# A change to a kernel

A Trainium2 kernel in Tile for eight cores. Each change is traced through the code before it is run; then its result is given, and at the end why.

## The inputs

From the reference program:

~~~python
D_MODEL = 1024
BATCH = 1
SEQ = 512
DEPTH = 2
N_MEM = 256
EPS = 1e-6
POOL_WINDOWS = (2, 4, 8, 16)
POOL_MAX_W = max(POOL_WINDOWS)
POOL_GROUPS = len(POOL_WINDOWS)
POOL_WIDTH = D_MODEL // 2
POOL_GROUP_DIM = POOL_WIDTH // POOL_GROUPS
SGU_WIDTH = D_MODEL // 2
SGU_GROUPS = 4
SGU_GROUP_DIM = SGU_WIDTH // SGU_GROUPS
SGU_CHUNK = 128
EVEN_IN = POOL_WIDTH + 2 * SGU_WIDTH
DIL_HEADS = 8
DIL_HEAD_DIM = 64
DIL_WIDTH = DIL_HEADS * DIL_HEAD_DIM
DIL_PAIRS = ((128, 1), (512, 4), (2048, 16))
DIL_BLOCK = 128
ROPE_THETA = 500000.0
ROPE_DIM = DIL_HEAD_DIM // 4
RET_HEADS = 4
RET_HEAD_DIM = 128
RET_WIDTH = RET_HEADS * RET_HEAD_DIM
RET_CHUNK = 128
RET_THETA = 10000.0
ODD_SIZES = (DIL_WIDTH, DIL_WIDTH, DIL_WIDTH, RET_WIDTH, RET_WIDTH, RET_WIDTH, RET_WIDTH)
ODD_IN = sum(ODD_SIZES)
XATTN_HEADS = 4
XATTN_HEAD_DIM = D_MODEL // XATTN_HEADS
D_FF = -(-8 * D_MODEL // (3 * 256)) * 256
N_EVEN = (DEPTH + 1) // 2
N_ODD = DEPTH // 2
_drawn_inputs = setup_float32
def setup_float32(seed: int = 0) -> dict:
    key = jax.random.key(0)
    ks = iter(jax.random.split(key, 32))
    f32 = jnp.float32
    def normal(shape, fan_in):
        return jax.random.normal(next(ks), shape, f32) * (fan_in ** -0.5)
    def gain(shape):
        return 1.0 + 0.02 * jax.random.normal(next(ks), shape, f32)
    return {
        "x": jax.random.normal(next(ks), (BATCH, SEQ, D_MODEL), f32),
        "mem": jax.random.normal(next(ks), (BATCH, N_MEM, D_MODEL), f32),
        "even_mix_norm": gain((N_EVEN, D_MODEL)),
        "even_w_in": normal((N_EVEN, D_MODEL, EVEN_IN), D_MODEL),
        "pool_w": normal((N_EVEN, POOL_GROUPS, POOL_GROUP_DIM, POOL_GROUP_DIM), POOL_GROUP_DIM),
        "pool_scale": gain((N_EVEN, POOL_WIDTH)),
        "sgu_norm": gain((N_EVEN, SGU_WIDTH)),
        "sgu_w": normal((N_EVEN, SGU_GROUPS, SGU_CHUNK, SGU_CHUNK), SGU_CHUNK),
        "sgu_b": gain((N_EVEN, SGU_GROUPS, SGU_CHUNK)),
        "even_w_out": normal((N_EVEN, POOL_WIDTH + SGU_WIDTH, D_MODEL), POOL_WIDTH + SGU_WIDTH),
        "odd_mix_norm": gain((N_ODD, D_MODEL)),
        "odd_w_in": normal((N_ODD, D_MODEL, ODD_IN), D_MODEL),
        "odd_w_out": normal((N_ODD, DIL_WIDTH + RET_WIDTH, D_MODEL), DIL_WIDTH + RET_WIDTH),
        "xattn_norm": gain((DEPTH, D_MODEL)),
        "mem_norm": gain((DEPTH, D_MODEL)),
        "xattn_wq": normal((DEPTH, D_MODEL, D_MODEL), D_MODEL),
        "xattn_wkv": normal((DEPTH, D_MODEL, 2 * D_MODEL), D_MODEL),
        "xattn_wo": normal((DEPTH, D_MODEL, D_MODEL), D_MODEL),
        "ffn_norm": gain((DEPTH, D_MODEL)),
        "ffn_w_gate_up": normal((DEPTH, D_MODEL, 2 * D_FF), D_MODEL),
        "ffn_w_down": normal((DEPTH, D_FF, D_MODEL), D_FF),
        "final_norm": gain((D_MODEL,)),
    }
def setup_float32(seed=0):
    import zlib
    import numpy as np
    out = dict(_drawn_inputs(seed))
    spreads = {}
    factors = {'even_mix_norm': 3.057,
     'pool_scale': 4.463,
     'sgu_norm': 8.0,
     'sgu_b': 6.559,
     'odd_mix_norm': 4.555,
     'xattn_norm': 8.0,
     'mem_norm': 8.0,
     'ffn_norm': 3.24,
     'final_norm': 2.754}
    for name, (base, spread) in spreads.items():
        noise = np.random.default_rng([zlib.crc32(name.encode()), seed]).standard_normal(out[name].shape)
        drawn = base * np.exp(spread * noise) if base else spread * noise
        out[name] = __import__('jax').numpy.asarray(drawn.astype(out[name].dtype))
    for name, factor in factors.items():
        out[name] = (out[name] * factor).astype(out[name].dtype)
    return out
def setup_inputs():
    return {k: jnp.asarray(v).astype(jnp.bfloat16) for k, v in setup_float32(0).items()}
~~~

## The kernel

This version passes the check below. Parts that the changes do not touch are left out, as marked.

~~~python
import numpy as np
import concourse.bass as bass
from concourse import mybir
from concourse.replica_groups import PhysicalAddress, get_dma_mask_from_physical, logical_to_physical_core_id
F16, BF, F32 = mybir.dt.float16, mybir.dt.bfloat16, mybir.dt.float32
ACT = mybir.ActivationFunctionType
ALU = mybir.AluOpType
AX = mybir.AxisListType
RG = [list(range(8))]
EPS = 1e-6
DFF, HID = 2816, 352
HC = [(0, 128), (128, 128), (256, 96)]
PIECES = [(0, 4), (4, 6), (6, 7), (7, 8)]
GPS = [(0, 2), (2, 4), (4, 8)]
LNEXP = "natural_log_exp_and_others"
SILU = "silu_and_others"
def input_shard_spec():
    return {"ffn_w_down": (None, ("core_a", "core_b", "hbm"), None)}
def _tables():
    t = {}
    pb = np.zeros((8, 128, 3, 256), np.float32)
    for r in range(8):
# ... lines 23 to 37 left out
    C = np.ones((64, 512)); S = np.zeros((64, 512))
# ... lines 39 to 46 left out
    C = np.concatenate([np.cos(ang), np.cos(ang)]); S = np.concatenate([-np.sin(ang), np.sin(ang)])
# ... lines 48 to 53 left out
    D = []
# ... lines 55 to 68 left out
def kernel(tc, ins, outs):
    nc = tc.nc
    V, A, G, T, SP = nc.vector, nc.scalar, nc.gpsimd, nc.tensor, nc.sync
    out = outs[0]
    tabs = {k: nc.inline_tensor(np.ascontiguousarray(v), name=f"tab_{k}") for k, v in _tables().items()}
    pid = nc.sync.partition_id()
# ... lines 75 to 77 left out
    def after(b, dep):
        tc.add_manual_dep(b.ins, dep.ins.name, mybir.DependencyInfo(mybir.DependencyClass.Sync, mybir.DependencyReason.DATA), reason="throttle")
    ET = mybir.EngineType
# ... lines 81 to 89 left out
    ):
        def ps(shape, dt=F32, nm="ps"):
            return pp.tile(shape, dt, name=nm, tag="ps")
        def psq(shape, dt=F32, nm="pq"):
            return pq.tile(shape, dt, name=nm, tag="pq")
        def xchg(parts):
            with tc.collective(replica_groups=RG, shared_outs=[d for _, d, _, _ in parts], sems=len(parts)) as cc:
                for sem, (kind, d, s, pat) in zip(cc.sems, parts):
                    inc = cc.remote_dma_broadcast_einops(d, s, remote_sem=sem, **{kind: pat})
                    cc.wait_inc(sem, inc, acquire=[d])
        wz = cp.tile([128, 512], F16, name="wz")
        V.memset(wz[:], 0.0)
        scr = cp.tile([128, 8], F32, name="scr")
        def warm(n):
            pz = pw.tile([128, 512], F32, name="pw", tag="pw")
            for _ in range(n):
                T.matmul(pz[:], wz[:, 0:128], wz[:], start=True, stop=True)
        x = ins["x"]
        xb = ap.tile([128, 2, 1024], BF, name="xb", tag="hs")
        for a in range(2):
            SP.dma_start(out=xb[:, a, :], in_=x[0, bass.ds(half * 256 + a * 128, 128), :])
        I16t = cp.tile([128, 128], F16, name="I16t"); A.dma_start(out=I16t[:], in_=tabs["ident"][:, :])
        I16 = I16t[:]
        w0 = ins["even_w_in"][0]
        wv0 = ap.tile([128, 8, 512], BF, name="wv0", tag="big")
        gn0 = cp.tile([8, 128], BF, name="gn0")
        A.dma_start(out=gn0[:], in_=ins["even_mix_norm"][:, :].flatten().rearrange("(k p) -> k p", p=128))
        gn = cp.tile([64, 128], BF, name="gn")
# ... lines 118 to 120 left out
        SP.dma_start(out=wv0[:, 0:4, :], in_=w0[0:512, 1024:1536].rearrange("(k p) n -> p k n", p=128))
        xh = ap.tile([16, 1024], BF, name="xh", tag="xh")
        SP.dma_start(out=xh[:], in_=x[0, bass.ds((half * 256 + 496) % 512, 16), :])
        SP.dma_start(out=wv0[:, 4:8, :], in_=w0[512:1024, 1024:1536].rearrange("(k p) n -> p k n", p=128))
        cmask = cp.tile([128, 128], F16, name="cmask")
        SP.dma_start(out=cmask[:], in_=tabs["cmask"][:, :])
        wau = ap.tile([128, 8, 2, 128], BF, name="wau", tag="wau")
        for j in range(2):
            SP.dma_start(out=wau[:, :, j, :], in_=w0[:, bass.ds(head * 128 + j * 512, 128)].rearrange("(k p) n -> p k n", p=128))
        pband = cp.tile([128, 3, 256], F16, name="pband")
        SP.dma_start(out=pband[:], in_=tabs["pband"][bass.ds(pid, 1), :, :, :].rearrange("a p b n -> (a p) b n"))
        sgw = cp.tile([128, 128], BF, name="sgw")
        G.dma_start(out=sgw[:], in_=ins["sgu_w"][0, bass.ds(ghead, 1), :, :].rearrange("g t s -> (g t) s"))
        sgn = cp.tile([128, 128], BF, name="sgn")
        G.dma_start(out=sgn[:], in_=ins["sgu_norm"][0:1, bass.ds(ghead * 128, 128)].broadcast_to([128, 128]))
        rows = cp.tile([1, 2, 128], BF, name="rows")
        G.dma_start(out=rows[:, 0, :], in_=ins["sgu_b"][0, bass.ds(ghead, 1), :])
        G.dma_start(out=rows[:, 1, :], in_=ins["pool_scale"][0:1, bass.ds(ghead * 128, 128)])
        poolw = cp.tile([128, 128], BF, name="poolw")
        G.dma_start(out=poolw[:], in_=ins["pool_w"][0, bass.ds(ghead, 1), :, :].rearrange("g c d -> (g c) d"))
        mem = ap.tile([128, 2, 1024], BF, name="mem", tag="hax")
        def load_xw(l):
            wk = wp.tile([128, 8, 256], BF, name=f"wk{l}", tag="wk")
            wv = wp.tile([128, 8, 256], BF, name=f"wv{l}", tag="wv")
            wq = wp.tile([128, 8, 256], BF, name=f"wq{l}", tag="wq")
            wo = wp.tile([128, 2, 1024], BF, name=f"wo{l}", tag="wo")
            kv = ins["xattn_wkv"][l]
            return (wk, wv, wq, wo), [
                lambda: SP.dma_start(out=wk[:], in_=kv[:, bass.ds(head * 256, 256)].rearrange("(k p) n -> p k n", p=128)),
                lambda: SP.dma_start(out=wq[:], in_=ins["xattn_wq"][l, :, bass.ds(head * 256, 256)].rearrange("(k p) n -> p k n", p=128)),
                lambda: SP.dma_start(out=wv[:], in_=kv[:, bass.ds(head * 256 + 1024, 256)].rearrange("(k p) n -> p k n", p=128)),
                lambda: SP.dma_start(out=wo[:], in_=ins["xattn_wo"][l, bass.ds(head * 256, 256), :].rearrange("(d p) n -> p d n", p=128))]
        def load_ffn(l):
            gu = wp.tile([128, 8, 2, HID], BF, name=f"gu{l}", tag="gu")
            dn = wp.tile([128, 3, 1024], BF, name=f"dn{l}", tag="dn")
            d = []
            for i in range(2):
                for j in range(2):
                    d.append(lambda i=i, j=j: SP.dma_start(out=gu[:, i * 4:i * 4 + 4, j, :], in_=ins["ffn_w_gate_up"][l, i * 512:(i + 1) * 512, bass.ds(pid * HID + j * DFF, HID)].rearrange("(k p) n -> p k n", p=128)))
            d.append(lambda: SP.dma_start(out=dn[:, 0:2, :], in_=ins["ffn_w_down"][l, 0:256, :].rearrange("(a p) n -> p a n", p=128)))
            d.append(lambda: SP.dma_start(out=dn[0:96, 2, :], in_=ins["ffn_w_down"][l, 256:352, :]))
            return (gu, dn), d
        def run(ds, dep=None):
            for d in ds:
                b = d()
                if dep is not None:
                    after(b, dep)
        xw0, xw0d = load_xw(0)
        run(xw0d[0:1])
        wout0 = wp.tile([128, 2, 1024], BF, name="wout0")
        for j in range(2):
            SP.dma_start(out=wout0[:, j, :], in_=ins["even_w_out"][0, bass.ds(head * 128 + j * 512, 128), :])
        xo = ap.tile([64, 1024], BF, name="xo", tag="xo")
# ... lines 174 to 177 left out
        lnc = cp.tile([128, 512], F32, name="lnc")
        dec = cp.tile([128, 512], F16, name="dec")
# ... lines 180 to 182 left out
        ones = cp.tile([128, 128], BF, name="ones")
        V.memset(ones[:], 1.0 / 1024)
        one1 = cp.tile([1, 1], F32, name="one1")
        V.memset(one1[:], 1.0)
        epsc = cp.tile([128, 1], F32, name="epsc")
        V.memset(epsc[:], EPS)
        mhalf = cp.tile([128, 4], F32, name="mhalf")
        V.memset(mhalf[:], -0.5)
        ss = ap.tile([128, 8], F32, name="ss")
# ... lines 192 to 194 left out
        ibf = cp.tile([128, 128], BF, name="ibf")
        V.tensor_copy(ibf[:], I16)
        If = cp.tile([128, 128], F32, name="If")
        V.tensor_copy(If[:], I16)
        gf = cp.tile([128, 9, 8], F32, name="gf")
        pt = psq([128, 8], BF)
        T.transpose(pt[:], gn0[:], ibf[0:8, 0:8])
        V.tensor_copy(gf[:, 0, :], pt[:])
        gx = cp.tile([128, 2, 8], F32, name="gx")
        def rsqrt(dst, src, scale):
            n = src.shape[0]
            A.activation(dst, src, ACT.Ln, bias=epsc[0:n, :], scale=scale)
            A.activation(dst, dst, ACT.Exp, scale=-0.5)
        junk = tp.tile([128, 1024], BF, name="junk", tag="junk", bufs=1)
        junkv = tp.tile([128, 512], BF, name="junkv", tag="junkv", bufs=1)
        junkm = ap.tile([128, 1024], BF, name="junkm", tag="nat")
        rstd = ap.tile([128, 8], F32, name="rstd")
        def pool_rstd(sl, n):
            G.tensor_scalar(rstd[:, sl], ss[:, sl], 1.0 / n, EPS, ALU.mult, ALU.add)
            G.tensor_tensor(rstd[:, sl], rstd[:, sl], mhalf[:, 0:sl.stop - sl.start], ALU.pow)
        def evac_gain(dst, src, gi, n):
            V.tensor_tensor(dst, src, gf[:, gi, :].unsqueeze(2).broadcast_to([128, 8, n]), ALU.mult)
        xT = ap.tile([128, 8, 272], F16, name="xT", tag="rcv")
        vps = [ps([128, 512], nm=f"vp{b}") for b in range(2)]
        def vproj(b, ks):
            for k in ks:
                T.matmul(vps[b][:], xT[:, k, b * 128:(b + 1) * 128], wv0[:, k, :], start=k == 0, stop=k == 7)
# ... lines 222 to 235 left out
        for b in range(2):
            vg = ap.tile([128, 512], F32, name=f"vg{b}", tag=f"vg{b}")
# ... lines 238 to 242 left out
        an = ap.tile([128, 3, 128], F16, name="an")
        un = ap.tile([128, 2, 128], F32, name="un")
# ... lines 245 to 261 left out
        pt = psq([128, 64], BF)
# ... lines 263 to 265 left out
        wsT = ap.tile([128, 128], F16, name="wsT")
        pt = psq([128, 128], BF)
# ... lines 268 to 272 left out
        cols = cp.tile([128, 2], F32, name="cols")
# ... lines 274 to 279 left out
        dT = ap.tile([128, 256], F16, name="dT")
        V.tensor_copy(dT[:], dps[:])
        mxp = ps([128, 2, 128], nm="mxp")
        for b in range(2):
            vn = ap.tile([128, 128], F16, name=f"vn{b}")
# ... lines 285 to 289 left out
        hid0 = ap.tile([128, 2, 256], F16, name="hid0")
        mns = [ap.tile([128, 1024], F16, name=f"mn{a}", tag=("ra", "nat")[a]) for a in range(2)]
# ... lines 292 to 294 left out
        pt = ps([128, 2, 128], F16, nm="ybp")
        for b in range(2):
            yb = ap.tile([128, 128], F16, name=f"yb{b}")
# ... lines 298 to 300 left out
        def mem_T(a):
            pt = psq([128, 8, 128], F16, nm="memp")
            for k in range(8):
                T.transpose(pt[:, k, :], mns[a][:, k * 128:(k + 1) * 128], I16)
            return pt
        def partials(lhs, rhs, evac):
            snd = ap.tile([128, 2, 8, 4, 32], F16, name="psnd", tag="hs")
            rcv = ap.tile([128, 2, 8, 4, 32], F16, name="prcv", tag="prcv")
# ... lines 309 to 317 left out
            return rcv, mm
        def gained(hg, hN, gi, i):
            sl = slice(i * 4, i * 4 + 4)
            V.tensor_tensor(hg[:, sl, :], hN[:, sl, :], gf[:, gi, sl].unsqueeze(2).broadcast_to([128, 4, 64]), ALU.mult)
        def send_half(hs, hN, i):
            hv = hN[:, i * 4:i * 4 + 4, :].rearrange("p k (h t) -> p h k t", h=2)
            hs4 = hs[:, i].rearrange("p (h j) k t -> p h j k t", h=2)
            V.tensor_copy(hs4[:, :, 0], hv)
            V.tensor_copy(hs4[:, :, 1], hs4[:, :, 0])
            V.tensor_copy(hs4[:, :, 2], hs4[:, :, 0])
            A.copy(hs4[:, :, 3], hs4[:, :, 0])
        def add_partials(rcv, hT, gi):
            hN = ap.tile([128, 8, 64], F32, name="hN", tag="hT", bufs=2)
            src = ap.tile([128, 8, 64], F16, name="hg", tag="hg")
            for i in range(2):
                add_half(hN, hT, sum_partials(rcv, i), i)
                gained(src, hN, gi, i)
            return hN, src
        def sum_partials(rcv, i):
            op = ps([128, 2, 4, 32], nm="psum_o")
            for hf in range(2):
                for r in range(4):
                    T.matmul(op[:, hf, :, :], I16, rcv[:, i, hf * 4 + r, :, :].rearrange("p c t -> p (c t)"), start=r == 0, stop=r == 3)
            return op
        def add_half(hN, hT, op, i):
            V.tensor_tensor(hN[:, i * 4:i * 4 + 4, :].rearrange("p c (h t) -> p c h t", h=2),
                            hT[:, i * 4:i * 4 + 4, :].rearrange("p c (h t) -> p c h t", h=2),
                            op[:].rearrange("p h c t -> p c h t"), ALU.add)
        def rms_sq(hT):
            sq = tp.tile([128, 8, 64], BF, name="sq", tag="sq", bufs=1)
            for i in range(2):
                A.activation(sq[:, i * 4:i * 4 + 4, :], hT[:, i * 4:i * 4 + 4, :], ACT.Square)
            return sq
        def rms_mm(sq, bank=None):
            mp = bank() if bank else psq([128, 64], nm="mp")
            for k in range(8):
                T.matmul(mp if bank else mp[:], ones[:], sq[:, k, :], start=k == 0, stop=k == 7)
            return mp
        def mem_k(l, xw, kT, d, ds):
            kp = ps([128, 256], nm="kp")
            for k in range(8):
                mm = T.matmul(kp[:], xw[0][:, k, d * 128:(d + 1) * 128], memT[l][:, k, :], start=k == 0, stop=k == 7)
                if d == 0 and k == 0:
                    run(ds, mm)
            A.copy(kT[:, d, :], kp[:])
            return kT
        def mem_v(l, xw, mid):
            t = ap.tile([128, 2, 256], F16, name="vT", tag="vT")
            for d in range(2):
                kp = ps([128, 256], nm="kp")
                for k in range(8):
                    T.matmul(kp[:], xw[1][:, k, d * 128:(d + 1) * 128], memT[l][:, k, :], start=k == 0, stop=k == 7)
                if d:
                    mid()
                V.tensor_copy(t[:, d, :], kp[:])
            return t
        def mem_qT(wq, ds):
            pts = []
            for d in range(2):
                pt = ps([128, 8, 128], BF, nm="wqp")
                for k in range(8):
                    mm = T.transpose(pt[:, k, :], wq[:, k, d * 128:(d + 1) * 128], ibf[:])
                    if d == 0 and k == 0:
                        run(ds, mm)
                pts.append(pt)
            return pts
        def mem_m(l, kT, wqT):
            M = ap.tile([128, 8, 256], F16, name="M", tag="M", bufs=1)
            for q in range(4):
# ... lines 387 to 391 left out
                if q % 2:
                    V.tensor_tensor(M[:, q * 2:q * 2 + 2, :], mp[:], gx[:, l, q * 2:q * 2 + 2].unsqueeze(2).broadcast_to([128, 2, 256]), ALU.mult)
                else:
                    for i in range(2):
                        A.activation(M[:, q * 2 + i, :], mp[:, i, :], ACT.Copy, scale=gx[:, l, q * 2 + i:q * 2 + i + 1])
            return M, mm
        def mem_n(l, xw, vT):
            wo = xw[3]
            N = ap.tile([128, 2, 1024], F16, name="N", tag="N", bufs=1)
            for ch in range(2):
                for kc in range(2):
                    np_ = ps([128, 512], nm="npz")
                    for d in range(2):
                        T.matmul(np_[:], vT[:, d, kc * 128:(kc + 1) * 128], wo[:, d, ch * 512:(ch + 1) * 512], start=d == 0, stop=d == 1)
                    (V.tensor_copy if kc else A.copy)(N[:, kc, ch * 512:(ch + 1) * 512], np_[:])
            return N
        def xattn_send(sq, hs):
            ha = ap.tile([128, 2, 4, 8, 32], F16, name="hax", tag="hax")
            mp = rms_mm(sq, lambda: pw.tile([128, 512], F32, name="pw", tag="pw")[:, 0:64])
            rs = ap.tile([128, 2, 4, 32], F32, name="rsx", tag="rsx")
            rtmp = tp.tile([128, 64], F32, name="rtmp")
            A.activation(rtmp[:], mp, ACT.Ln, bias=epsc[:])
            A.activation(rs[:], rtmp[:].rearrange("p (h t) -> p h t", h=2).unsqueeze(2).broadcast_to([128, 2, 4, 32]), ACT.Exp, scale=-0.5)
            ra = ap.tile([128, 8, 32], F32, name="rax", tag="rax")
            xchg([("rearrange", ha[:, i], hs[:, i], "R p S k t -> S p k R t") for i in range(2)] + [
                  ("rearrange", ra[:], rs[:].rearrange("p h j t -> p (h j) t"), "R p S t -> S p R t")])
            return ha, ra
        def xattn_scores(ha, ra, M):
            sp_ = [ps([128, 256], nm=f"sp{b}") for b in range(2)]
            ms, mm = [], None
            rcs_ = tp.tile([128, 2], F32, name="rcs_")
            for b in range(2):
                V.tensor_tensor_reduce(junkv[:, b * 128:b * 128 + 128], ra[:, b * 4:b * 4 + 4, :].rearrange("p r t -> p (r t)"), If[:], 1.0, 0.0, ALU.mult, ALU.add, rcs_[:, b:b + 1])
            for i in range(2):
                for b in range(2):
# ... lines 427 to 429 left out
            for b in range(2):
                m = tp.tile([128, 1], F32, name="xm")
                V.tensor_reduce(m[:], sp_[b][:], AX.X, ALU.max, negate=True)
                ms.append(m)
            for b in range(2):
                V.tensor_tensor(ms[b][:], ms[b][:], rcs_[:, b:b + 1], ALU.mult)
            return sp_, ms, rcs_, mm
        def xattn_exp(sp_, ms, rcs_):
            Pns = []
            for b in range(2):
                P = tp.tile([128, 256], F16, name="P", tag="P")
                l_ = tp.tile([128, 1], F32, name="xl")
                A.activation(P[:], sp_[b][:], ACT.Exp, bias=ms[b][:], scale=rcs_[:, b:b + 1], accum_out=l_[:])
                V.reciprocal(l_[:], l_[:])
                Pn = tp.tile([128, 256], F16, name="Pn", tag="Pn")
                V.tensor_scalar(Pn[:], P[:], l_[:], None, ALU.mult)
                Pns.append(Pn)
            return Pns
        def xattn_probs(Pns):
            PT = ap.tile([128, 2, 256], F16, name="PT", tag="PT")
            pt = psq([128, 2, 256], F16)
            for b in range(2):
                for kc in range(2):
                    T.transpose(pt[:, kc, b * 128:(b + 1) * 128], Pns[b][:, kc * 128:(kc + 1) * 128], I16)
            for kc in range(2):
                (V.tensor_copy if kc else A.copy)(PT[:, kc, :], pt[:, kc, :])
            return PT
        def gather(hT, hg):
            mp = rms_mm(rms_sq(hT))
            rs = ap.tile([128, 64], F32, name="rsg", tag="rsg")
            rsqrt(rs[:], mp[:], 1.0)
            ha = ap.tile([128, 8, 512], F16, name="ha", tag="ha")
            ra = ap.tile([128, 512], F32, name="ra", tag="ra")
            hgv = hg[:].rearrange("p k (h t) -> p (k h) t", h=2)
            parts = [("repeat", ha[:, k0:k1, :].rearrange("p k (h r t) -> p (k h) r t", h=2, r=8), hgv[:, k0 * 2:k1 * 2, :], "R p c t -> S p c R t") for k0, k1 in GPS]
            parts.append(("repeat", ra[:].rearrange("p (h r t) -> p h r t", h=2, r=8), rs[:].rearrange("p (h t) -> p h t", h=2), "R p c t -> S p c R t"))
            xchg(parts)
            return ha, ra
        def ffn(l, hT, hg, w, gates, gi, fill):
            gu, dn = w
            ha, ra = gather(hT, hg)
            A.preload_act_table_set(SILU)
            fill.get("ag", lambda: warm(3))()
            aT = ap.tile([128, 3, 512], F16, name="ffa", tag="ffa")
            pzs = []
            def mms(c, j, ks):
                o, n = HC[c]
                for k in ks:
                    mm = T.matmul(pzs[c][j][0:n, :], gu[:, k, j, o:o + n], ha[:, k, :], start=k == 0, stop=k == 7)
                    run(gates.get((c, j, k), ()), mm)
            def act(c):
                n = HC[c][1]
                pz = pzs[c]
                g1 = tp.tile([128, 512], F32, name="g1")
                V.tensor_tensor(g1[0:n, :], pz[0][0:n, :], ra[0:n, :], ALU.mult)
                g2 = tp.tile([128, 512], F16, name="g2")
                A.activation(g2[0:n, :], g1[0:n, :], ACT.Silu)
                u1 = tp.tile([128, 512], F16, name="u1")
                V.tensor_tensor(u1[0:n, :], pz[1][0:n, :], ra[0:n, :], ALU.mult)
                V.tensor_tensor(aT[0:n, c, :], g2[0:n, :], u1[0:n, :], ALU.mult)
            for c in range(2):
                pzs.append([ps([128, 512], nm="pg"), ps([128, 512], nm="pu")])
            for k0, k1 in GPS[:-1]:
                for c in range(2):
# ... lines 494 to 496 left out
            for c in range(2):
                for j in range(2):
                    mms(c, j, hi)
                act(c)
            pzs.append([ps([128, 512], nm="pg"), ps([128, 512], nm="pu")])
            for j in range(2):
                mms(2, j, range(8))
            act(2)
            A.preload_act_table_set(LNEXP)
            snd = ap.tile([128, 4096], F16, name="snd", tag="ha")
            rcv = ap.tile([128, 4096], F16, name="rcv", tag="rcv")
            def piece(t, c0, c1):
                return t[:, c0 * 512:c1 * 512].rearrange("p (s c n) -> p s c n", s=8, c=c1 - c0)
            def slot(c):
                c0, c1 = next(p for p in PIECES if p[0] <= c < p[1])
                return piece(snd, c0, c1)[:, :, c - c0, :].rearrange("p s (h t) -> p s h t", h=2)
            for ch in range(2):
                pds = [ps([128, 512], nm="pd") for _ in range(4)]
                ks = [(c, k) for k0 in ((0, 1), (2,)) for c in range(4) for k in k0] if ch == 0 else [(c, k) for c in range(4) for k in range(3)]
                for c, k in ks:
                    n = HC[k][1]
                    T.matmul(pds[c][:], dn[0:n, k, (ch * 4 + c) * 128:(ch * 4 + c + 1) * 128], aT[0:n, k, :], start=k == 0, stop=k == 2)
                    if k == 2:
                        (A.copy if c % 2 else V.tensor_copy)(slot(ch * 4 + c), pds[c][:].rearrange("p (h s t) -> p s h t", h=2, s=8))
            xchg([("rearrange", piece(rcv, c0, c1), piece(snd, c0, c1), "R p S c t -> S p R c t") for c0, c1 in PIECES])
            hN = ap.tile([128, 8, 64], F32, name="hN", tag="hT", bufs=2)
            hg = ap.tile([128, 8, 64], F16, name="hg", tag="hg") if gi < 8 else ap.tile([128, 8, 64], F32, name="hf", tag="vg0")
            for q, (c0, c1) in enumerate(PIECES):
                fill.get(q, lambda: 0)()
                op = ps([128, c1 - c0, 64], nm="fsum")
                for r in range(8):
                    T.matmul(op[:], I16, piece(rcv, c0, c1)[:, r], start=r == 0, stop=r == 7)
                V.tensor_tensor(hN[:, c0:c1, :], hT[:, c0:c1, :], op[:], ALU.add)
                V.tensor_tensor(hg[:, c0:c1, :], hN[:, c0:c1, :], gf[:, gi, c0:c1].unsqueeze(2).broadcast_to([128, c1 - c0, 64]), ALU.mult)
            return hN, hg
        w1 = ins["odd_w_in"][0]
        win1 = ap.tile([128, 8, 640], BF, name="win1", tag="big")
        def wl(o, n, start):
            return lambda: SP.dma_start(out=win1[:, :, o:o + n], in_=w1[:, bass.ds(start, n)].rearrange("(k p) n -> p k n", p=128))
        hd = pid // 2
        w1d = [wl(0, 64, pid * 64), wl(64, 64, pid * 64 + 512), wl(128, 128, hd * 128 + 1536), wl(256, 128, hd * 128 + 2048),
               wl(384, 64, pid * 64 + 1024), wl(448, 64, pid * 64 + 3072), wl(512, 64, pid * 64 + 2560),
               wl(576, 64, hd * 128 + 2560 + (1 - pid % 2) * 64)]
        perm = cp.tile([128, 256], F16, name="perm")
        dcs = cp.tile([128, 1024], F16, name="dcs")
        rcs = cp.tile([128, 1024], F16, name="rcs")
        t1d = [lambda: SP.dma_start(out=perm[:], in_=tabs["perm"][:, :]), lambda: SP.dma_start(out=dcs[:], in_=tabs["dcs"][:, :]),
               lambda: SP.dma_start(out=rcs[:], in_=tabs["rcs"][:, :])]
        wout1 = wp.tile([128, 8, 1024], BF, name="wout1")
        wo1d = [lambda q=q, j=j: SP.dma_start(out=wout1[j * 64:(j + 1) * 64, q * 2:q * 2 + 2, :],
                                              in_=ins["odd_w_out"][0, j * 512 + q * 128:j * 512 + q * 128 + 128, :].rearrange("(r p) n -> p r n", p=64))
                for q in range(4) for j in range(2)]
        wkv1 = ap.tile([128, 8, 2, 128], BF, name="wkv1", tag="wau")
        wq1 = ap.tile([128, 1024], BF, name="wq1", tag="vg1")
        woc = ap.tile([128, 8, 128], BF, name="woc", tag="vg0")
        x1d = [lambda j=j: SP.dma_start(out=wkv1[:, :, j, :], in_=ins["xattn_wkv"][1, :, bass.ds(pid * 128 + j * 1024, 128)].rearrange("(k p) n -> p k n", p=128)) for j in range(2)]
        x1d += [lambda: SP.dma_start(out=wq1[:], in_=ins["xattn_wq"][1, bass.ds(pid * 128, 128), :]),
                lambda: SP.dma_start(out=woc[:], in_=ins["xattn_wo"][1, :, bass.ds(pid * 128, 128)].rearrange("(k p) n -> p k n", p=128))]
        kvm = ap.tile([128, 2, 256], F16, name="kvm", tag="kT")
        kva = [ap.tile([128, 8, 256], F16, name=f"kva{j}", tag=t) for j, t in enumerate(("M", "N"))]
        Mm = ap.tile([128, 4, 256], F16, name="Mm", tag="xo")
        Nm = ap.tile([128, 8, 128], F16, name="Nm", tag="xh")
        Ma = [wp.tile([128, 8, 256], F16, name=f"Ma{h}", tag=t) for h, t in enumerate(("wk", "wv", "wq", "wo"))]
        Na = [ap.tile([128, 8, 2, 128], F16, name=f"Na{h}", tag=t) for h, t in enumerate(("hs", "hax", "prcv", "hs2"))]
        def x1_kv(j):
            kp = ps([128, 256], nm="kp")
            for k in range(8):
                T.matmul(kp[:], wkv1[:, k, j, :], memT[1][:, k, :], start=k == 0, stop=k == 7)
            A.copy(kvm[:, j, :], kp[:])
        wqT1 = ap.tile([128, 8, 128], BF, name="wqT1", tag="wqT")
        def x1_q():
            pt = ps([128, 8, 128], BF, nm="wqp")
            for k in range(8):
                T.transpose(pt[:, k, :], wq1[:, k * 128:(k + 1) * 128], ibf[:])
            V.tensor_copy(wqT1[:], pt[:])
        def x1_kvx():
            xchg([("repeat", kva[j][:], kvm[:, j, :], "R p n -> S p R n") for j in range(2)])
        def x1_m():
            for i in range(2):
                mp = ps([128, 2, 256], nm="mpz")
                for hh in range(2):
                    h = i * 2 + hh
                    for d in range(2):
                        T.matmul(mp[:, hh, :], wqT1[:, h * 2 + d, :], kva[0][:, h * 2 + d, :], start=d == 0, stop=d == 1)
                if i:
                    A.activation(Mm[:, 2:4, :], mp[:], ACT.Copy, scale=1.0 / 16)
                else:
                    V.tensor_scalar(Mm[:, 0:2, :], mp[:], 1.0 / 16, None, ALU.mult)
        def x1_n():
            for i in range(2):
                np_ = ps([128, 2, 2, 128], nm="npz")
                for hh in range(2):
                    h = i * 2 + hh
                    for kc in range(2):
                        for d in range(2):
                            T.matmul(np_[:, hh, kc, :], kva[1][:, h * 2 + d, kc * 128:(kc + 1) * 128], woc[:, h * 2 + d, :], start=d == 0, stop=d == 1)
                (A.copy if i else V.tensor_copy)(Nm[:, i * 4:i * 4 + 4, :], np_[:].rearrange("p a b n -> p (a b) n"))
        def x1_mnx():
            xchg([("repeat", Ma[h][:], Mm[:, h, :], "R p n -> S p R n") for h in range(4)] + [
                  ("repeat", Na[h][:].rearrange("p c b n -> p c (b n)"), Nm[:, 2 * h:2 * h + 2, :].rearrange("p b n -> p (b n)"), "R p n -> S p R n") for h in range(4)])
        def xattn_local(hT, h16, gi):
            sq = rms_sq(hT)
            sp_ = [ps([128, 256], nm=f"S{i}") for i in range(2)]
            mm = None
            r1 = ap.tile([128, 1], F32, name="r1")
            def scores(h, ks):
                for k in ks:
                    T.matmul(sp_[h // 2][h % 2 * 64:h % 2 * 64 + 64, :], h16[:, k, :], Ma[h][:, k, :], start=k == 0, stop=k == 7)
            for h in range(4):
                scores(h, range(4))
            rp = psq([128, 1], nm="rp")
            for j in range(2):
                for k in range(8):
                    T.matmul(rp[j * 64:j * 64 + 64, :], sq[:, k, :], ones[:, 0:1], start=k == 0, stop=k == 7)
            rsqrt(r1[:], rp[:], 1.0)
            PT = ap.tile([128, 2, 2, 128], F16, name="PT1", tag="PT")
            for h in range(4):
                scores(h, range(4, 8))
            ops = [ps([128, 4, 64], nm="xo") for _ in range(2)]
            for op in ops:
                T.matmul(op[:].rearrange("p c t -> p (c t)"), wz[:, 0:128], wz[:, 0:256], start=True, stop=False)
            warm(2)
            Ps, ms = [], []
            for i in range(2):
                m = tp.tile([128, 1], F32, name="xm1", tag="xm")
                V.tensor_reduce(m[:], sp_[i][:], AX.X, ALU.max, negate=True)
                V.tensor_tensor(m[:], m[:], r1[:], ALU.mult)
                P = tp.tile([128, 256], F16, name="P1", tag="P")
                l_ = tp.tile([128, 1], F32, name="xl1", tag="xl")
                A.activation(P[:], sp_[i][:], ACT.Exp, bias=m[:], scale=r1[:], accum_out=l_[:])
                Ps.append((P, l_))
            for i in range(2):
                P, l_ = Ps[i]
                V.reciprocal(l_[:], l_[:])
                Pn = tp.tile([128, 256], F16, name="Pn1", tag="Pn")
                V.tensor_scalar(Pn[:], P[:], l_[:], None, ALU.mult)
                pt = psq([128, 2, 128], F16, nm="xpt")
                for kc in range(2):
                    T.transpose(pt[:, kc, :], Pn[:, kc * 128:(kc + 1) * 128], I16)
                (V.tensor_copy if i else A.copy)(PT[:, i], pt[:])
            for i in range(2):
                hks = range(i * 4, i * 4 + 4)
                for hk, c in [(hk, c) for cg in range(2) for c in range(cg * 4, cg * 4 + 4) for hk in hks] if i else [(hk, c) for hk in hks for c in range(8)]:
                    h, kc = hk // 2, hk % 2
                    T.matmul(ops[c // 4][:, c % 4, :], Na[h][:, c, kc, :], PT[:, i, kc, h % 2 * 64:h % 2 * 64 + 64], start=False, stop=hk == 7 and c % 4 == 3)
            hN = ap.tile([128, 8, 64], F32, name="hN", tag="hT", bufs=2)
            hg = ap.tile([128, 8, 64], F16, name="hg", tag="hg")
            for i in range(2):
                V.tensor_tensor(hN[:, i * 4:i * 4 + 4, :], hT[:, i * 4:i * 4 + 4, :], ops[i][:], ALU.add)
                gained(hg, hN, gi, i)
            return hN, hg
        f1, f1d = load_ffn(1)
        hT = ap.tile([128, 8, 64], F32, name="hT0", tag="hT", bufs=2)
        memT = [ap.tile([128, 8, 256], F16, name=f"memT{l}") for l in range(2)]
        mpts = [mem_T(0)]
        evac_gain(memT[0][:, :, 0:128], mpts[0][:], 4, 128)
        rcv, mm = partials(lambda k, c: wout0[:, k, c * 128:(c + 1) * 128], hid0, (A.copy, V.tensor_copy))
        A.preload_act_table_set(LNEXP)
        mpts.append(mem_T(1))
        pto = ps([128, 8, 64], BF, nm="pto")
        for k in range(8):
            T.transpose(pto[:, k, :], xo[:, k * 128:(k + 1) * 128], ibf[0:64, 0:64])
        evac_gain(memT[0][:, :, 128:256], mpts[1][:], 4, 128)
        A.copy(hT[:], pto[:])
        wqps = mem_qT(xw0[2], f0d[0:1])
        hN = ap.tile([128, 8, 64], F32, name="hN", tag="hT", bufs=2)
        hx = ap.tile([128, 2, 8, 4, 32], F16, name="hs", tag="hs2")
        sq = tp.tile([128, 8, 64], BF, name="sq", tag="sq", bufs=1)
        ops = [sum_partials(rcv, i) for i in range(2)]
        wqT = ap.tile([128, 2, 1024], BF, name="wqT", tag="wqT")
        kT = ap.tile([128, 2, 256], F16, name="kT", tag="kT")
        for i in range(2):
            add_half(hN, hT, ops[i], i)
            send_half(hx, hN, i)
            A.activation(sq[:, i * 4:i * 4 + 4, :], hN[:, i * 4:i * 4 + 4, :], ACT.Square)
            V.tensor_copy(wqT[:, i, :], wqps[i][:].rearrange("p k n -> p (k n)"))
            kT = mem_k(0, xw0, kT, i, t1d[0:2] + wo1d[0:2])
        hT = hN
        ha, ra = xattn_send(sq, hx)
        def mem_gain(b):
            evac_gain(memT[1][:, :, b * 128:(b + 1) * 128], mpts[b][:], 5, 128)
# ... lines 678 to 680 left out
        mem_gain(1)
        sc = xattn_scores(ha, ra, M)
        run(f0d[1:4] + x1d[1:3] + ld[0:1], sc[3])
        Pn = []
        vT = mem_v(0, xw0, lambda: Pn.extend(xattn_exp(*sc[:3])))
        PT = xattn_probs(Pn)
        N = mem_n(0, xw0, vT)
        rcv, mm = partials(lambda k, c: N[:, k, c * 128:(c + 1) * 128], PT, (A.copy, V.tensor_copy))
        run(ld[1:2], mm)
        x1_kv(0)
        hT, hg = add_partials(rcv, hT, 6)
        gates = {(0, 0, 0): f0d[4:6], (0, 1, 0): x1d[3:4], (1, 0, 0): w1d[0:2], (0, 0, 2): w1d[2:4], (1, 0, 2): w1d[4:6],
                 (0, 0, 4): w1d[6:8] + t1d[2:3]}
        hT, hg = ffn(0, hT, hg, f0, gates, 1, {"ag": lambda: (x1_kv(1), x1_q(), x1_kvx()), 0: x1_m})
        ha, ra = gather(hT, hg)
# ... lines 696 to 698 left out
        def zt(c, ks):
            for k in ks:
                mm = T.matmul(pzs[c][:], win1[:, k, c * 128:(c + 1) * 128], ha[:, k, :], start=k == 0, stop=k == 7)
            return mm
        rcol = ap.tile([128, 4], F32, name="rcol")
        def evac_raw(c):
            rw = ap.tile([128, 512], F16, name=f"raw{c}", tag=f"raw{c}")
            if c:
                A.copy(rw[:], pzs[c][:])
            else:
                V.tensor_tensor(rw[:], pzs[c][:], ra[:], ALU.mult)
            raw[c] = rw
        def rotate(c):
            p2 = ps([128, 512], nm="prw")
            T.matmul(p2[:], perm[:, 0:128] if c == 0 else perm[:, 128:256], raw[c][:], start=True, stop=True)
            t1 = ap.tile([128, 512], F16, name=f"rt1{c}", tag=f"rt1{c}")
            V.tensor_tensor(t1[:], raw[c][:], cs[c][:, 0:512], ALU.mult)
            t2 = tp.tile([128, 512], F16, name="rt2", tag="rt2")
            V.tensor_tensor(t2[:], p2[:], cs[c][:, 512:1024], ALU.mult)
            o = ap.tile([128, 512], F16, name=f"rot{c}")
            V.tensor_tensor(o[:], t1[:], t2[:], ALU.add)
            rot[c] = o
        nat = ap.tile([128, 4, 256], F16, name="nat", tag="nat")
        def natural(b):
            pz = ps([128, 256], nm="pzn")
            for k in range(8):
                T.matmul(pz[:], ha[:, k, b * 128:(b + 1) * 128], win1[:, k, 384:640], start=k == 0, stop=k == 7)
            A.activation(nat[:, b, :], pz[:], ACT.Copy, scale=rcol[:, b:b + 1])
        for ks in [range(*g) for g in GPS[:-1]]:
            for c in (0, 1):
# ... lines 729 to 736 left out
        for b in range(4):
            V.tensor_tensor_reduce(junkv[:, b * 128:b * 128 + 128], ra[:, b * 128:(b + 1) * 128], If[:], 1.0, 0.0, ALU.mult, ALU.add, rcol[:, b:b + 1])
        zt(2, range(4))
        rotate(1)
        pk = ps([64, 512], nm="pk")
        T.matmul(pk[:], I16[:, 64:128], rot[0][:], start=True, stop=True)
        kc = ap.tile([64, 512], F16, name="kc")
        A.copy(kc[:], pk[:])
# ... lines 745 to 748 left out
        ls, Ps, AT, PTs = ap.tile([128, 4], F32, name="ls"), {}, [], {}
        sg = ap.tile([128, 4, 64], F32, name="rsg_")
        def dil_scores(ib):
            w = (ib + 1) * 128
            sp_ = ps([128, 512], nm="ds")
            mm = T.matmul(sp_[:, 0:w], rot[0][0:64, ib * 128:ib * 128 + 128], kc[:, 0:w], start=True, stop=True)
            sb = tp.tile([128, 512], F32, name="dsb", tag="g1")
            m = tp.tile([128, 1], F32, name="dm", tag="dm", bufs=4)
            V.tensor_tensor_reduce(sb[:, 0:w], sp_[:, 0:w], lnc[:, 512 - w:512], -0.125, 3.0e38, ALU.add, ALU.min, m[:])
            P = ap.tile([128, 512], F16, name=f"dP{ib}", tag=f"raw{(ib + 1) % 4}")
            A.activation(P[:, 0:w], sb[:, 0:w], ACT.Exp, bias=m[:], scale=-1.0, accum_out=ls[:, ib:ib + 1])
            Ps[ib] = P
            return mm
        def ret_scores(jb):
            n = 512 - jb * 128
            sp_ = ps([128, 512], nm="rs")
            T.matmul(sp_[:, 0:n], rot[2][:, jb * 128:(jb + 1) * 128], rot[1][:, jb * 128:512], start=True, stop=True)
            at = ap.tile([128, 512], F16, name=f"AT{jb}")
            V.scalar_tensor_tensor(at[:, 0:n], sp_[:, 0:n], rcol[:, jb:jb + 1], dec[:, 0:n], ALU.mult, ALU.mult)
            AT.append(at)
        def dil_T(ib):
            pt = psq([128, 4, 128], F16)
            for jb in range(ib + 1):
                T.transpose(pt[:, jb, :], Ps[ib][:, jb * 128:(jb + 1) * 128], I16)
            PT = ap.tile([128, 4, 128], F16, name=f"dPT{ib}", tag=f"rt1{(ib + 1) % 4}")
            A.copy(PT[:, 0:ib + 1, :], pt[:, 0:ib + 1, :])
            PTs[ib] = PT
        def dil_y(ib):
            for jb in range(ib + 1):
                T.matmul(yc[:, ib, :], PTs[ib][:, jb, :], nat[:, jb, 0:64], start=jb == 0, stop=jb == ib)
# ... lines 779 to 788 left out
        thc = ap.tile([128, 4, 64], F32, name="rth")
        yrs = [ps([128, 2, 128], nm="yr0")]
        st = ap.tile([128, 4, 6], F32, name="bst")
        mv = ap.tile([128, 4, 2], F32, name="bmv")
        rs4 = ap.tile([128, 4], F32, name="rs4")
        rsq = ap.tile([128, 4], F32, name="rsq")
        V.tensor_tensor(rsq[:], rcol[:], rcol[:], ALU.mult)
        yn = ap.tile([128, 4, 2, 64], F16, name="yn")
        ysnd = ap.tile([128, 8, 2, 32], F16, name="ysnd")
        def ret_y(ib):
            for jb in range(ib + 1):
                o = (ib - jb) * 128
                T.matmul(yrs[ib // 2][:, ib % 2, :], AT[jb][:, o:o + 128], nat[:, jb, 128:256], start=jb == 0, stop=jb == ib)
        def ret_n(ib):
            V.bn_stats(st[:, ib, :], yrs[ib // 2][:, ib % 2, :])
            V.bn_aggr(mv[:, ib, :], st[:, ib, :])
# ... lines 805 to 808 left out
        dil_scores(0)
        V.tensor_scalar(thc[:], nat[:, :, 64:128], -80.0, None, ALU.max)
        ret_scores(3)
        yrs.append(ps([128, 2, 128], nm="yr1"))
        yc = ps([128, 4, 64], nm="yc")
        A.activation(thc[:], thc[:], ACT.Exp, scale=-1.0)
        dil_T(3)
        A.activation(thc[:], thc[:], ACT.Ln, bias=1.0)
        dil_T(2)
        ret_y(2)
        ret_y(3)
        A.activation(thc[:], thc[:], ACT.Exp, scale=-1.0)
        ret_n(2)
        ret_n(3)
        V.tensor_tensor(rs4[:], mv[:, :, 1], rsq[:], ALU.mult)
        A.activation(rs4[:], rs4[:], ACT.Ln, bias=epsc[:])
        A.activation(rs4[:], rs4[:], ACT.Exp, scale=-0.5)
        dil_T(1)
        dil_T(0)
        V.reciprocal(ls[:], ls[:])
        warm(2)
        V.tensor_tensor(sg[:], nat[:, :, 64:128], thc[:], ALU.mult)
        V.tensor_tensor(rs4[:], rs4[:], rcol[:], ALU.mult)
        for ib in (0, 1, 2, 3):
            dil_y(ib)
        warm(3)
        V.tensor_tensor(sg[:], sg[:], rs4[:].unsqueeze(2).broadcast_to([128, 4, 64]), ALU.mult)
        pts = []
        for ib in range(4):
            i = ib // 2
            A.activation(yn[:, ib, 0, :], yc[:, ib, :], ACT.Copy, scale=ls[:, ib:ib + 1])
            V.scalar_tensor_tensor(yn[:, ib, 1, :], yrs[i][:, ib % 2, 0:64], mv[:, ib, 0:1], sg[:, ib, :], ALU.subtract, ALU.mult)
            if ib % 2 == 0:
                pts.append(psq([128, 2, 128], F16, nm="ynp"))
            T.transpose(pts[i][:, ib % 2, :], yn[:, ib, :, :].rearrange("p a b -> p (a b)"), I16)
        for i in range(2):
            (V.tensor_copy if i else A.copy)(ysnd[:, :, i, :], pts[i][:].rearrange("p b (s t) -> p (b s) t", s=4))
        yrc = ap.tile([128, 8, 64], F16, name="yrc")
        xchg([("rearrange", yrc[:], ysnd[:].rearrange("p s h t -> p s (h t)"), "R p S t -> S p R t")])
        h16 = ap.tile([128, 8, 64], F16, name="h16", tag="hg")
        hN = ap.tile([128, 8, 64], F32, name="hN", tag="hT", bufs=2)
        warm(4)
        for i in range(2):
            op = ps([128, 4, 64], nm="op")
            for c in range(4):
                for k in range(8):
                    mm = T.matmul(op[:, c, :], wout1[:, k, (i * 4 + c) * 128:(i * 4 + c + 1) * 128], yrc[:, k, :], start=k == 0, stop=k == 7)
            if i == 0:
                run(f1d, mm)
            V.tensor_tensor(hN[:, i * 4:i * 4 + 4, :], hT[:, i * 4:i * 4 + 4, :], op[:], ALU.add)
            gained(h16, hN, 3, i)
        hT, hg = xattn_local(hN, h16, 7)
        hT, hf = ffn(1, hT, hg, f1, {}, 8, {})
        sq = rms_sq(hT)
        rp = psq([64, 1], nm="rp")
        fps = []
        for i in range(2):
            pt = ps([64, 512], nm="fin")
            for k in range(4):
                T.transpose(pt[:, k * 128:(k + 1) * 128], hf[:, i * 4 + k, :], If[:])
            fps.append(pt)
        for k in range(8):
            T.matmul(rp[:], sq[:, k, :], ones[:, 0:1], start=k == 0, stop=k == 7)
        rsf = ap.tile([64, 1], F32, name="rsf")
        rsqrt(rsf[:], rp[:], 1.0)
        fo = ap.tile([64, 2, 512], BF, name="fo", tag="xo")
        A.activation(fo[:, 0, :], fps[0][:], ACT.Copy, scale=rsf[:])
        V.tensor_scalar(fo[:, 1, :], fps[1][:], rsf[:], None, ALU.mult)
        fa = wout1[0:64].rearrange("p r (i n) -> p i r n", i=2)
        with tc.collective(replica_groups=RG, shared_outs=[wout1[:]], sems=2) as cc:
            for arm in tc.SwitchCoreId([ET.Pool]):
                base = arm.logical - arm.logical % 8
                phys = [logical_to_physical_core_id(base + r, arm.node_id_4) for r in range(8)]
                masks = [get_dma_mask_from_physical(p, phys[0]) for p in phys]
                dst = PhysicalAddress.from_phys(phys[0], node_id=arm.node_id_4)
                rank = arm.logical % 8
                if not rank:
                    cc.wait_entry_barrier(synchronizes=[wout1[:]])
                for i in range(2):
                    if rank:
                        cc.remote_dma(fa[:, i, rank, :], fo[:, i, :], remote_sem=cc.sems[i], pid=dst.pnc, routing_id=dst.rid, dma_engine_mask=masks[rank])
                    else:
                        cc.wait_inc(cc.sems[i], sum(bin(m).count("1") for m in masks[1:]), acquire=[fa[:, i]])
        for i in range(2):
            for j in range(2):
                (SP if j else A).dma_start(out=out[0, j * 256 + 32:(j + 1) * 256, i * 512:(i + 1) * 512].rearrange("(r p) n -> p r n", p=32), in_=fa[j * 32:(j + 1) * 32, i, 1:8, :])
        for j in range(2):
            (SP if j else A).dma_start(out=out[0, j * 256:j * 256 + 32, :].rearrange("p (i n) -> p i n", i=2), in_=fo[j * 32:(j + 1) * 32])
~~~

## The check

Each version is built for the chip and then run in the instruction-level simulator with its race detector on. The run must end, and the outputs must be finite and agree with the reference within bounds. A version can fail by a data race, a semaphore race, a deadlock, NaN or inf, wrong values, a read of memory that it has not written, or a refusal by the build. The simulator fills memory that was never written with NaN and refuses most reads of bytes that still belong to an earlier tile. Tile gives a tile its slot at its first write; tiles of one tag take their slots in the order in which the code first writes them, while other ready work may be reordered; a deadlock over slots is found when the kernel is built. The race detector takes semaphore waits and drains, with what follows from them, as order. Queue order serves between TensorE's matmuls and transposes, except in the row-tile case below; on another engine it does not order a compute instruction's write after an earlier compute instruction's read, whatever the distance. It also counts as data races, when nothing orders them, two engines on one PSUM bank and 32-partition quadrant, reads included; two matmuls from different row tiles of one tiling mode into one bank and quadrant; and two Pool instructions in which different Q7 cores both read or both write the same 16 partitions, the cores being counted from each operand's start partition. A wait on an engine's compute instruction covers its earlier compute instructions. Most reads of SBUF or PSUM bytes last written under another tensor's name are refused, padding included.

## Change 1, to the kernel above

~~~diff
--- before.py
+++ after.py
@@ -520,13 +520,16 @@
                         (A.copy if c % 2 else V.tensor_copy)(slot(ch * 4 + c), pds[c][:].rearrange("p (h s t) -> p s h t", h=2, s=8))
             xchg([("rearrange", piece(rcv, c0, c1), piece(snd, c0, c1), "R p S c t -> S p R c t") for c0, c1 in PIECES])
             hN = ap.tile([128, 8, 64], F32, name="hN", tag="hT", bufs=2)
-            hg = ap.tile([128, 8, 64], F16, name="hg", tag="hg") if gi < 8 else ap.tile([128, 8, 64], F32, name="hf", tag="vg0")
+            hg = ap.tile([128, 8, 64], F16, name="hg", tag="hg") if gi < 8 else None
             for q, (c0, c1) in enumerate(PIECES):
                 fill.get(q, lambda: 0)()
                 op = ps([128, c1 - c0, 64], nm="fsum")
                 for r in range(8):
                     T.matmul(op[:], I16, piece(rcv, c0, c1)[:, r], start=r == 0, stop=r == 7)
                 V.tensor_tensor(hN[:, c0:c1, :], hT[:, c0:c1, :], op[:], ALU.add)
+                if gi == 8:
+                    final(q, hN)
+                    continue
                 V.tensor_tensor(hg[:, c0:c1, :], hN[:, c0:c1, :], gf[:, gi, c0:c1].unsqueeze(2).broadcast_to([128, c1 - c0, 64]), ALU.mult)
             return hN, hg
         w1 = ins["odd_w_in"][0]
@@ -858,23 +861,34 @@
             V.tensor_tensor(hN[:, i * 4:i * 4 + 4, :], hT[:, i * 4:i * 4 + 4, :], op[:], ALU.add)
             gained(h16, hN, 3, i)
         hT, hg = xattn_local(hN, h16, 7)
-        hT, hf = ffn(1, hT, hg, f1, {}, 8, {})
-        sq = rms_sq(hT)
-        rp = psq([64, 1], nm="rp")
-        fps = []
-        for i in range(2):
-            pt = ps([64, 512], nm="fin")
-            for k in range(4):
-                T.transpose(pt[:, k * 128:(k + 1) * 128], hf[:, i * 4 + k, :], If[:])
-            fps.append(pt)
-        for k in range(8):
-            T.matmul(rp[:], sq[:, k, :], ones[:, 0:1], start=k == 0, stop=k == 7)
-        rsf = ap.tile([64, 1], F32, name="rsf")
+        dg = ap.tile([128, 8, 128], F32, name="dg", tag="ra")
+        fin = []
+        for c in range(8):
+            G.tensor_scalar(dg[:, c, :], If[:], gf[:, 8, c:c + 1], None, ALU.mult)
+        sqf = tp.tile([128, 8, 64], BF, name="sq", tag="sq", bufs=1)
+        def transposed(hN, q):
+            for c in range(*PIECES[q]):
+                o = c // 4 * 64
+                T.matmul(fin[0][o:o + 64, c % 4 * 128:c % 4 * 128 + 128], hN[:, c, :], dg[:, c, :], start=True, stop=True)
+        def final(q, hN):
+            c0, c1 = PIECES[q]
+            A.activation(sqf[:, c0:c1, :], hN[:, c0:c1, :], ACT.Square)
+            if q == 0:
+                fin.append(ps([128, 512], nm="fin"))
+            else:
+                transposed(hN, q - 1)
+        hT, _ = ffn(1, hT, hg, f1, {}, 8, {"ag": lambda: warm(3)})
+        rp = psq([128, 1], nm="rp")
+        for j in range(2):
+            for k in range(8):
+                T.matmul(rp[j * 64:j * 64 + 64, :], sqf[:, k, :], ones[:, 0:1], start=k == 0, stop=k == 7)
+        transposed(hT, 3)
+        rsf = ap.tile([128, 1], F32, name="rsf")
         rsqrt(rsf[:], rp[:], 1.0)
-        fo = ap.tile([64, 2, 512], BF, name="fo", tag="xo")
-        A.activation(fo[:, 0, :], fps[0][:], ACT.Copy, scale=rsf[:])
-        V.tensor_scalar(fo[:, 1, :], fps[1][:], rsf[:], None, ALU.mult)
-        fa = wout1[0:64].rearrange("p r (i n) -> p i r n", i=2)
+        fo = ap.tile([128, 512], BF, name="fo", tag="xo")
+        A.activation(fo[:, 0:256], fin[0][:, 0:256], ACT.Copy, scale=rsf[:])
+        V.tensor_scalar(fo[:, 256:512], fin[0][:, 256:512], rsf[:], None, ALU.mult)
+        fa = wout1[:, :, 0:512]
         with tc.collective(replica_groups=RG, shared_outs=[wout1[:]], sems=2) as cc:
             for arm in tc.SwitchCoreId([ET.Pool]):
                 base = arm.logical - arm.logical % 8
@@ -885,12 +899,18 @@
                 if not rank:
                     cc.wait_entry_barrier(synchronizes=[wout1[:]])
                 for i in range(2):
+                    sl = slice(i * 64, i * 64 + 64)
                     if rank:
-                        cc.remote_dma(fa[:, i, rank, :], fo[:, i, :], remote_sem=cc.sems[i], pid=dst.pnc, routing_id=dst.rid, dma_engine_mask=masks[rank])
+                        cc.remote_dma(fa[sl, rank, :], fo[sl, :], remote_sem=cc.sems[i], pid=dst.pnc, routing_id=dst.rid, dma_engine_mask=masks[rank])
                     else:
-                        cc.wait_inc(cc.sems[i], sum(bin(m).count("1") for m in masks[1:]), acquire=[fa[:, i]])
+                        cc.wait_inc(cc.sems[i], sum(bin(m).count("1") for m in masks[1:]), acquire=[fa[sl]])
+        def rows_of(i, j):
+            return out[0, j * 256:(j + 1) * 256, i * 512:(i + 1) * 512].rearrange("(r p) n -> p r n", p=32)
         for i in range(2):
             for j in range(2):
-                (SP if j else A).dma_start(out=out[0, j * 256 + 32:(j + 1) * 256, i * 512:(i + 1) * 512].rearrange("(r p) n -> p r n", p=32), in_=fa[j * 32:(j + 1) * 32, i, 1:8, :])
-        for j in range(2):
-            (SP if j else A).dma_start(out=out[0, j * 256:j * 256 + 32, :].rearrange("p (i n) -> p i n", i=2), in_=fo[j * 32:(j + 1) * 32])
+                o = i * 64 + j * 32
+                (SP if j else A).dma_start(out=rows_of(i, j)[:, 0, :], in_=fo[o:o + 32, :])
+        for i in range(2):
+            for j in range(2):
+                o = i * 64 + j * 32
+                (SP if j else A).dma_start(out=rows_of(i, j)[:, 1:8, :], in_=fa[o:o + 32, 1:8, :])
~~~

### Trace

1. The diff, hunk by hunk.
 - `ffn` tail: for `gi == 8` there is no `hf` tile (tag `vg0`). Each piece calls `final(q, hN)` and skips the gain multiply.
 - Before `ffn(1)`: new `dg` [128, 8, 128] F32 with tag `ra`, written by eight `G.tensor_scalar`. New `sqf` takes tag `sq`, bufs=1. New `transposed` writes F32 matmuls into one PSUM bank `fin[0]`. New `final` does squares and the previous piece's transposes.
 - After `ffn(1)`: `rp` becomes [128, 1] in two 64-row halves, `rsf` becomes [128, 1], and `fo` becomes [128, 512] (tag `xo`). `fa` is `wout1[:, :, 0:512]`.
 - Collective: the slices are now partition halves `sl` with the same two semaphores. The output DMAs are regrouped through `rows_of`.

2. `ffn` tail. PIECES is (0,4), (4,6), (6,7), (7,8). At q=0 `final` squares chunks 0..3 and appends `fin`. At q=1 it squares 4..5 and transposes 0..3. At q=2 it transposes 4..5, and at q=3 it transposes 6. After the call `transposed(hT, 3)` does chunk 7. All eight chunks are covered, and all eight columns of `sqf` are written before `rp` reads them. With `gi == 8`, `hg` is None and the `continue` precedes its use. `final` is defined before the call.

3. `sqf` and tag `sq`. Could `sqf`, made before `ffn`, block the tile that `rms_sq` makes in `gather(hT, hg)`? A slot goes to a tile at its first write. The first write of `sqf` is in `final(0, hN)`, after the exchange of pieces. The first write of the gather's `sq` comes earlier in code. The gather's `sq` is read only by `rms_mm`, so it retires and `sqf` follows. The single slot serves them in that order.

4. `dg` and tag `ra`. Other tiles with that tag are `mns[0]` (`tag=("ra", "nat")[a]`) and, in every `gather`, `ra = ap.tile([128, 512], F32, name="ra", tag="ra")`. Here `dg` differs from `sqf`: its first write is at once, at `G.tensor_scalar(dg[:, c, :], If[:], gf[:, 8, c:c + 1], None, ALU.mult)`, before `ffn(1, ...)` is entered. In code order the first writes of the tag are: `mns[0]`, the `ra` of `ffn(0)`, the `ra` of the odd layer's gather, `dg`, then the `ra` of `ffn(1)`.
 - Does `dg` retire before the last of these needs a slot? Its readers are the matmuls `T.matmul(fin[0][...], hN[:, c, :], dg[:, c, :], ...)`. The first runs at q=1 of the final loop and the last is in `transposed(hT, 3)`.
 - `hN` there is `hT + op`, with `op` summed from `rcv`, which the exchange of `snd` fills. `snd` comes from `aT`, and `aT` comes from `act(c)`, which computes `V.tensor_tensor(g1[0:n, :], pz[0][0:n, :], ra[0:n, :], ALU.mult)`. So every reader of `dg` depends on the `ra` of `ffn(1)`.
 - With one slot, `ra` waits for the release of `dg`, and the release of `dg` waits for `ra`. That is a cycle.

5. How many slots has tag `ra`? The `ap` pool line is left out, and neither `ra` nor `dg` gives `bufs`, so the pool's default decides.
 - The printed tiles give evidence: `hT` asks for `bufs=2` by name, while `raw{c}`, `rt1{c}`, `vg{b}` and the four tags of `Na` are spelled apart so that several live at once.
 - A sum of `ap` tags at one slot, in KiB per partition: big 10, rcv 8, ha 8, memT 8, hs 4, hax 4, prcv 4, hs2 4, M 4, N 4, wau 4, wqT 4, raw 4, AT 4, ffa 3, rot 3, rt1 3, vg0+vg1 4, xh 2, xo 2, nat 2, ra 4. That is about 97, with `hT` 4 and some smaller tiles beside.
 - Doubled, this is over 190 without `M`, `N` exempted, and still over 180 with them exempted. `wp` adds about 53 at one slot each (wk, wv, wq, wo 16, gu 11, dn 6, wout0 4, wout1 16). The Trainium skill's SBUF page gives about 208 KiB usable per partition, so a default of two does not fit. The default is one, and the cycle of step 4 stands.

6. Could the scheduler put `dg` after `ra`? Tiles of one tag are first written in code order, so the Pool writes keep their place ahead of the gather's receive. Reordering other ready work does not break the cycle.

7. Remaining places: `fin`. Column halves at partitions 0 and 64 of one bank use the full 128 rows of K, so there is one row tile. Each matmul has start=True and stop=True with nothing accumulated later, so the cleared bits do no harm. `fin[0]` is held through the pieces while `fsum` tiles rotate; the count of `ps` slots is on a left-out line, but earlier code holds several at once (`sp_` and `ops` together make four).

8. Operands. The `dg` writes read `If` and `gf` in SBUF on Pool, which is legal, and partitions match core by core. `gf[:, 8, :]` is the final-gain column the old code also used through `gi` 8. `hN` F32 against `dg` F32 gives hN.T times diag(gain), the gained transpose.

9. Output. `fa[sl, rank, :]` and `fo[sl, :]` are both [64, 512]. Half i holds columns i*512 onward, since `o = c // 4 * 64`. `rows_of(i, j)` has [32, 8, 512], with row block 0 from `fo` and 1..7 from `fa`. Each `wait_inc` acquires the half that its senders write.

10. The finding in step 4 comes first, since slots are settled while the kernel is built. The forecast is a deadlock over the single `ra` slot: `dg` holds it until after `ffn(1)`, and `ffn(1)` cannot receive its own `ra` until it is free. The one unseen line is the pool's slot count, which the space sum bounds to one.

Verdict before the run: it deadlocks (chance of passing: 5 in 100).

### Result

The version deadlocked.

~~~text
concourse.bass_interp.DeadlockException: Deadlock detected!
Tile ra_1615 (needed by I-1616, InstRemoteDMABroadcastHostgenTriggerAnt from kernel.py::96) is waiting for a slot of tag 'ra' (without tag= or offset=, a tile's tag is its name) of pool 'act' (bufs=1); all of that tag's slots are held by dg_1589.
If the tiles on a line above must be live at the same time, raise bufs= for their tag or give some of them another tag.
Core 0, ins I-1618, InstRemoteDMABroadcastHostgenTriggerAnt from kernel.py::98 deadlocked waiting for instruction I-1616, InstRemoteDMABroadcastHostgenTriggerAnt from kernel.py::96 to complete in instruction I-1618
Core 0, ins I-1619, InstRemoteWaitInc from kernel.py::99 deadlocked waiting for instruction I-1618, InstRemoteDMABroadcastHostgenTriggerAnt from kernel.py::98 to complete in instruction I-1619
Core 0, ins I-1619, InstRemoteWaitInc from kernel.py::99 deadlocked waiting for instruction I-1616, InstRemoteDMABroadcastHostgenTriggerAnt from kernel.py::96 to complete in instruction I-1619
Core 0, ins I-1620, InstRemoteDMABroadcastHostgenTriggerAnt from kernel.py::98 deadlocked waiting for instruction I-1616, InstRemoteDMABroadcastHostgenTriggerAnt from kernel.py::96 to complete in instruction I-1620
Core 0, ins I-1620, InstRemoteDMABroadcastHostgenTriggerAnt from kernel.py::98 deadlocked waiting for instruction I-1619, InstRemoteWaitInc from kernel.py::99 to start in instruction I-1620
Core 0, ins I-1621, InstRemoteWaitInc from kernel.py::99 deadlocked waiting for instruction I-1620, InstRemoteDMABroadcastHostgenTriggerAnt from kernel.py::98 to complete in instruction I-1621
Core 0, ins I-1621, InstRemoteWaitInc from kernel.py::99 deadlocked waiting for instruction I-1616, InstRemoteDMABroadcastHostgenTriggerAnt from kernel.py::96 to complete in instruction I-1621
Core 0, ins I-1622, InstRemoteDMABroadcastHostgenTriggerAnt from concourse/k
~~~

## Trying a fix

Step 4 found this cycle: `ra_1615`, the receive buffer of I-1616, waits for the only `ra` slot of pool `act` (bufs=1), held by `dg_1589`. `dg` needs a slot idle from here to the end; tag `M`, last used by `kva[0]`, supplies one.

~~~diff
--- before.py
+++ after.py
@@ -862,5 +862,5 @@
             gained(h16, hN, 3, i)
         hT, hg = xattn_local(hN, h16, 7)
-        dg = ap.tile([128, 8, 128], F32, name="dg", tag="ra")
+        dg = ap.tile([128, 8, 128], F32, name="dg", tag="M")
         fin = []
         for c in range(8):
~~~

`kva[0]` is last read by `x1_m` in `ffn(0)`, so `dg` gets slot `M` early and no later printed tile asks for it. Both take 4 KiB; tag `ra` falls from 4 KiB to 2 KiB. The remaining risks are a left-out use of `M` and a second fault in the new final code, such as the count of `ps` slots or the F32 matmuls into `fin`. A pass is likely. Chance of passing: 87 in 100.

The patched version passed the check.

The run confirms that slot `M` holds `dg` through `ffn(1)`, and that no second fault stood behind the deadlock. It is no evidence from a chip, since none ran it. The patch cures the fault and gives up no part of the change; `dg` now waits for the reads of `kva[0]`. "The receive buffer of I-1616" is inexact: line 96 is the `with tc.collective(...)` line, whose `shared_outs` include `ra`.

## Why change 1 failed

Tile gives a tile its slot at its first write and takes the tiles of one tag in code order, so where the tag has one slot, a tile written before `ffn(1, ...)` must not need that call's own tile of the same tag for its release. Before the change each `ra` of tag `ra` was read out before the next gather, and the gain was multiplied in without a `dg`, so no tile held the slot across a later gather.

On a chip. The build stops while the instructions are being ordered, so no program exists and nothing reaches a chip.

The trace in hindsight. Step 4 decided it, and step 6 rightly left the scheduler no way out.

Step 5 is false in "rt1 3": `rotate` uses three of these tags, but `dPT{ib}` takes `rt1{(ib + 1) % 4}` for `ib` 0 to 3, so there are four tags of 1 KiB each, which makes 4. The sum becomes about 98, and the conclusion drawn from it does not change.

Step 5 inferred one slot from a left-out line by a rough sum; the message settles it. Step 7 left the `ps` slot count open. The patched version keeps the `fin` bank, the halved `rp` and the output regrouping, so it passes the check with all of them in place.

To carry over. When a new tile borrows an existing tag in a one-slot pool, list the tag's first writes in code order and check that no use of any tile on the list depends on a tile of that tag that is first written after it.
